# A change to a kernel

A Trainium2 kernel in Tile. Each change is traced through the code before it is run; then its result is given, and at the end why.

## The inputs

From the reference program:

~~~python
D_MODEL = 1024
BATCH = 1
SEQ = 1024
DEPTH = 1
MEM_LEN = 256
D_MIX = D_MODEL
D_SGU = D_MIX // 2
SGU_HEADS = 4
SGU_HEAD_DIM = D_SGU // SGU_HEADS
CHUNK = 128
D_RWKV = D_MIX - D_SGU
RWKV_HEAD_DIM = 64
RWKV_HEADS = D_RWKV // RWKV_HEAD_DIM
DECAY_LORA = 64
ICL_LORA = 64
C_SGU = 3 * D_SGU
C_RWKV = 4 * D_RWKV + DECAY_LORA + ICL_LORA
C_IN = C_SGU + C_RWKV
XATTN_HEADS = 4
XATTN_HEAD_DIM = D_MODEL // XATTN_HEADS
RMS_EPS = 1e-6
LN_EPS = 1e-5
GN_EPS = 64e-5
kernel_name = 'hybrid_sgu_rwkv7_memxattn'
_first_inputs = setup_inputs
~~~

The reference program's inputs, by name, type and shape:

~~~text
x: float32 [1, 1024, 1024]
mem: float32 [1, 256, 1024]
ln_mix_g: float32 [1, 1024]
w_in: float32 [1, 1024, 3712]
sgu_ln_g: float32 [1, 512]
sgu_ln_b: float32 [1, 512]
sgu_ws: float32 [1, 4, 128, 128]
sgu_bs: float32 [1, 4, 128]
sgu_out_g: float32 [1, 512]
rw_mu: float32 [1, 2176]
rw_w0: float32 [1, 512]
rw_w2: float32 [1, 64, 512]
rw_a0: float32 [1, 512]
rw_a2: float32 [1, 64, 512]
rw_k_k: float32 [1, 512]
rw_k_a: float32 [1, 512]
rw_r_k: float32 [1, 8, 64]
rw_gn_g: float32 [1, 512]
rw_gn_b: float32 [1, 512]
w_out: float32 [1, 1024, 1024]
ln_x_g: float32 [1, 1024]
ln_mem_g: float32 [1, 1024]
w_q: float32 [1, 1024, 1024]
w_kv: float32 [1, 1024, 2048]
w_o: float32 [1, 1024, 1024]
ln_f_g: float32 [1024]
~~~

## The kernel

This version passes the check below. Parts that the changes do not touch are left out, as marked.

~~~python
from contextlib import ExitStack, nullcontext
import math
from itertools import chain
import concourse.bass as bass
import concourse.tile as tile
from concourse import mybir
from concourse._compat import with_exitstack
F32 = mybir.dt.float32
F32R = mybir.dt.float32r
AF = mybir.ActivationFunctionType
ALU = mybir.AluOpType
AX = mybir.AxisListType
PSUM = bass.MemoryType.PSUM
DRAM = bass.MemoryType.DRAM
P = 128
T = 1024
KT = 8
HT = 512
C = 64
NC = HT // C
NPAIR = 4
LOGA = math.exp(-0.5)
SHIFT = 19.4
W_RAW = 3
QC = 4
NRA = 3
W_Y1 = (0.0, 0.03)
W_G = (0.01, 0.18)
W_T0 = (0.28, 0.40)
W_Y0 = (0.55, 0.57)
W_T1 = (0.58, 0.68)
W_S = (0.64, 1.0)
W_E = (0.30, 0.98)
W_F = (0.08, 0.36)
W_C = (0.0, 1.0)
N_PROJ = (14, 28, 28)
W_HL = 3
N_KV = (11, 14)
N_AHEAD = 3
N_X = 3
P_RAW = 4
P_HL = 2
LAG = 2
W_KF = (0, 0.858)
W_VF = (0.5, 1.1)
W_TH = (0.454, 0.7)
W_TP = (0.874, 0.894)
W_X0 = (0.072, 1.092)
W_X1 = (0.0, 1.0)
CST = {}
_o = 0
for _n, _w in (("ident", 128), ("blk", 128), ("blk2", 2), ("mask_r", 64), ("mask_a", 64),
               ("m16", 64), ("m32", 64), ("causal", 128), ("ones", 128),
               ("id16", 256), ("rmask", 512)):
    CST[_n] = (_o, _w)
    _o += _w
CST_W = _o
CST_1 = CST["id16"][0]
VEC = {}
# ... lines 60 to 64 left out
VEC_W = _o
@with_exitstack
def tile_hybrid_block(ctx: ExitStack, tc: tile.TileContext, x, xT, mem, memT, cst_d, vec_d, w_sv, w_blk, w2_d, a2_d,
                      wsT_d, bs_d, w_out_d, w_qT_d, w_kv_d, w_o_d, lnf_d, out):
    nc = tc.nc
    const = ctx.enter_context(tc.tile_pool(name="const", bufs=1))
    big = ctx.enter_context(tc.tile_pool(name="big", bufs=1))
    wp = ctx.enter_context(tc.tile_pool(name="wp", bufs=1))
    psA = ctx.enter_context(tc.tile_pool(name="psA", bufs=3, space=PSUM))
    psB = ctx.enter_context(tc.tile_pool(name="psB", bufs=1, space=PSUM))
    psC = ctx.enter_context(tc.tile_pool(name="psC", bufs=1, space=PSUM))
    dram = ctx.enter_context(tc.tile_pool(name="dram", bufs=1, space=DRAM))
    def mm_ps():
        return psA.tile([P, 512], F32, name="mm")
    def co_ps():
        return psB.tile([P, 512], F32, name="co", bufs=2)
    def cb_ps():
        return psB.tile([P, 512], F32, name="cb")
    def ce_ps():
        return psB.tile([P, 512], F32, name="co", bufs=2)
    cst = const.tile([P, CST_1], F32, name="cst")
    vec = const.tile([P, VEC_W], F32, name="vec")
    nc.sync.dma_start(out=vec, in_=vec_d)
    def cs_(n):
        o, w = CST[n]
        return cst[:, o:o + w]
    def vc(n, i):
        o, _ = VEC[n]
        return vec[:, o + i:o + i + 1]
    def vcs(n):
        o, w = VEC[n]
        return vec[:, o:o + w]
    ident = cs_("ident")
    ones = cs_("ones")
    mhalf = const.tile([P, 16], F32, name="mhalf")
    nc.gpsimd.memset(mhalf, -0.5)
    shiftp = const.tile([P, 2], F32, name="shiftp")
    nc.gpsimd.memset(shiftp[:, 0:1], SHIFT)
    nc.gpsimd.memset(shiftp[:, 1:2], -SHIFT)
    warm = const.tile([P, 1], F32, name="warm")
    nc.scalar.activation(out=warm, in_=shiftp[:, 0:1], func=AF.Square)
    der = const.tile([P, 17 + 7 * 4], F32, name="der")
# ... lines 107 to 112 left out
    s_r = const.tile([P, 8], F32, name="s_r")
    mr = const.tile([P, 2], F32, name="mr")
    mbc = const.tile([P, 256], F32, name="mbc")
    y_scr = dram.tile([KT, P, T], F32, name="y_scr")
    kv_scr = dram.tile([16, P, 256], F32, name="kv_scr")
    def rsqrt_small(dst, src, scale, eps, pool):
        n = src.shape[-1] if len(src.shape) == 2 else None
        t = pool.tile([P, 16], F32, name="rs_t")[:, 0:n]
        nc.vector.tensor_scalar(out=t, in0=src, scalar1=scale, scalar2=eps, op0=ALU.mult, op1=ALU.add)
        nc.gpsimd.tensor_tensor(out=dst, in0=t, in1=mhalf[:, 0:n], op=ALU.pow)
    def split(hi, lo, src, eng=None):
        nc.scalar.copy(out=hi, in_=src)
        (eng or nc.vector).tensor_tensor(out=lo, in0=src, in1=hi.bitcast(F32), op=ALU.subtract)
    def fetch(src, shape):
        raw = wp.tile(shape, F32, name="w_raw", bufs=W_RAW)
        nc.sync.dma_start(out=raw, in_=src)
        return raw
    def halves(raw, shape, eng=None):
        hi = wp.tile(shape, F32R, name="w_hi", bufs=W_HL)
        lo = wp.tile(shape, F32R, name="w_lo", bufs=W_HL)
        split(hi, lo, raw, eng)
        return hi, lo
    def load_split(src, shape, eng=None):
        return halves(fetch(src, shape), shape, eng)
    def load_blk(src, eng=None):
        return [load_split(src[:, 4 * g:4 * g + 4, :], [P, 4, P], eng) for g in range(2)]
    def mm3(ps, lh, ll, rh, rl, first, last):
        nc.tensor.matmul(ps, lh, rh, start=first, stop=False)
        nc.tensor.matmul(ps, lh, rl, start=False, stop=False)
        nc.tensor.matmul(ps, ll, rh, start=False, stop=last)
    def col_sum(st, i, src):
        for j in range(2):
            nc.tensor.matmul(st[64 * j:64 * j + 64, 2 * i:2 * i + 2], src[:, 64 * j:64 * j + 64], ones[:, 0:2],
                             start=True, stop=True)
    def col_rstd(r, st, n, scale, eps, pool):
        rsqrt_small(r, st[:, 0:2 * n:2], scale, eps, pool)
    def bcast_cols(r, n, ps, pool):
        bc = pool.tile([P, 4, P], F32, name="st_bc")
        nc.scalar.copy(out=bc[:, 0:n, :], in_=r.unsqueeze(2).broadcast_to([P, n, P]))
        for i in range(n):
            nc.tensor.transpose(out=ps[:, i * P:(i + 1) * P], in_=bc[:, i, :], identity=ident)
    xh = [big.tile([P, T], F32R, name=f"xh{k}", tag=f"big0{k}") for k in range(KT)]
    xl = [big.tile([P, T], F32R, name=f"xl{k}", tag=f"big1{k}") for k in range(KT)]
    def weave(streams):
        order = sorted((lo + (hi - lo) * (i + 0.5) / max(n, 1), j)
                       for j, (g, n, lo, hi) in enumerate(streams) for i in range(n))
        for _, j in order:
            next(streams[j][0], None)
    def drain(g):
        for _ in g:
            pass
    sgv = ctx.enter_context(ExitStack())
    sv_p = sgv.enter_context(tc.tile_pool(name="sgv", bufs=1))
    vh = sv_p.tile([P, KT, 512], F32R, name="vh")
    vl = sv_p.tile([P, KT, 512], F32R, name="vl")
    vn = sv_p.tile([P, 8, 512], F32, name="vn")
    def v_tile(i):
        ps = mm_ps()
# ... lines 171 to 175 left out
        vg = sv_p.tile([P, 512], F32, name="vg", bufs=2)
        nc.scalar.activation(out=vg, in_=ps, func=AF.Gelu)
        st = sv_p.tile([P, 6], F32, name="bst", bufs=2)
        mv = sv_p.tile([P, 2], F32, name="bmv", bufs=2)
        nc.vector.bn_stats(out=st, in_=vg)
        nc.vector.bn_aggr(out=mv, in_=st)
        rs = sv_p.tile([P, 1], F32, name="brs", bufs=2)
# ... lines 183 to 186 left out
    with tc.tile_pool(name="pre", bufs=1) as pre:
        mh = pre.tile([P, KT, 256], F32R, name="mh")
        ml = pre.tile([P, KT, 256], F32R, name="ml")
        def p_fetch(b, g):
            if g == 0:
                return fetch(w_kv_d[b][:, 0:4, :], [P, 4, P])
            raw = pre.tile([P, 4, P], F32, name="p_raw", bufs=P_RAW)
            nc.sync.dma_start(out=raw, in_=w_kv_d[b][:, 4:8, :])
            return raw
        def p_halves(raw, g):
            if g == 0:
                return halves(raw, [P, 4, P])
            hi = pre.tile([P, 4, P], F32R, name="p_hi", bufs=P_HL)
            lo = pre.tile([P, 4, P], F32R, name="p_lo", bufs=P_HL)
            split(hi, lo, raw)
            return hi, lo
        xr = [[None] * 4, [None] * 4]
        def x_load(h, k2):
            xr[h][k2] = t = pre.tile([P, 2, HT], F32, name=f"xr{h}{k2}", tag=f"xr{k2}")
            nc.sync.dma_start(out=t, in_=xT[:, 2 * k2:2 * k2 + 2, h * HT:(h + 1) * HT])
        mraw = [pre.tile([P, 4, 256], F32, name=f"mraw{g}", tag=f"xr{2 + g}") for g in range(2)]
        raws = []
        for g in range(2):
            for i in range(2):
                nc.sync.dma_start(out=mraw[g][:, 2 * i:2 * i + 2, :], in_=memT[:, 4 * g + 2 * i:4 * g + 2 * i + 2, :])
                if i == 0:
                    raw = wp.tile([P, 4, P], F32, name="w_raw", bufs=W_RAW)
# ... lines 214 to 216 left out
        for kk in range(KT):
# ... lines 218 to 221 left out
            if kk % 4 == 0:
                kv0s.append(halves(raws[kk // 4], [P, 4, P]))
        def kv_gen(b, hl=None):
            ps = mm_ps()
            for g in range(2):
# ... lines 227 to 248 left out
        def kv_evac(b):
            ps = pend[b]
            pend[b] = kv = pre.tile([P, 256], F32, name="kv", bufs=3)
            nc.scalar.copy(out=kv, in_=ps[:, 0:256])
        def kv_store(b):
            nc.sync.dma_start(out=kv_scr[b], in_=pend.pop(b))
        def x_half(h):
            ts = slice(h * HT, (h + 1) * HT)
            acc = []
            for k2 in range(4):
                sq = pre.tile([P, 2, HT], F32, name="sq", bufs=3)
# ... lines 260 to 272 left out
            xs = pre.tile([P, 4], F32, name="xs")
# ... lines 274 to 286 left out
        def v_weights():
            for k in range(KT):
                split(vh[:, k, :], vl[:, k, :], fetch(w_sv[:, k, :], [P, 512]))
                yield
# ... lines 291 to 317 left out
    def z_block(b, evac):
        for _ in z_gen(b, evac):
            pass
    with tc.tile_pool(name="sgu", bufs=1) as sg_p:
        mst = sg_p.tile([P, 2], F32, name="mst")
        for i in range(2):
            mt = sg_p.tile([P, T], F32, name="ut", bufs=2)
# ... lines 325 to 334 left out
        wsm = sg_p.tile([P, 4, P], F32, name="wsm")
        nc.sync.dma_start(out=wsm, in_=wsT_d)
        nc.vector.tensor_tensor(out=wsm, in0=wsm, in1=cs_("causal").unsqueeze(1).broadcast_to([P, 4, P]), op=ALU.mult)
        bsb = sg_p.tile([P, 4, P], F32, name="bsb")
        nc.sync.dma_start(out=bsb, in_=bs_d.unsqueeze(0).broadcast_to([P, 4, P]))
        w1 = co_ps()
        nc.tensor.matmul(w1, ones, wsm.rearrange("p h t -> p (h t)"), start=True, stop=True)
# ... lines 342 to 344 left out
        acc = sg_p.tile([P, T], F32, name="acc")
        for j in range(4):
            ut = sg_p.tile([P, T], F32, name="ut", bufs=2)
            q = sg_p.tile([P, T], F32, name="q", bufs=2)
            sg = sg_p.tile([P, T], F32, name="sg", bufs=2)
            def u_evac(h, ps, ut=ut):
                nc.scalar.activation(out=ut[:, h * HT:(h + 1) * HT], in_=ps, func=AF.Gelu)
            def g_evac(h, ps, sg=sg):
                th = sg_p.tile([P, HT], F32, name="gth", bufs=2)
                nc.scalar.activation(out=th, in_=ps, func=AF.Tanh, scale=0.5)
                nc.vector.scalar_tensor_tensor(out=sg[:, h * HT:(h + 1) * HT], in0=th, scalar=1.0, in1=ps,
                                               op0=ALU.add, op1=ALU.mult)
            z_block(j, u_evac)
            z_block(4 + j, g_evac)
            for h in range(2):
                ts = slice(h * HT, (h + 1) * HT)
                sv = co_ps()
                for c in range(4):
# ... lines 363 to 365 left out
                nc.vector.scalar_tensor_tensor(out=qq.rearrange("p (c t) -> p c t", c=4),
                                               in0=sv.rearrange("p (c t) -> p c t", c=4), scalar=vc("s_lng", j),
                                               in1=bsb[:, j, :].unsqueeze(1).broadcast_to([P, 4, P]),
                                               op0=ALU.mult, op1=ALU.add)
                nc.vector.tensor_tensor(out=qq, in0=qq, in1=ut[:, ts], op=ALU.mult)
                if j == 0:
                    nc.scalar.activation(out=acc[:, ts], in_=qq, func=AF.Square)
                else:
                    sq = sg_p.tile([P, HT], F32, name="ssq", bufs=2)
# ... lines 375 to 378 left out
            nc.sync.dma_start(out=y_scr[j], in_=q)
        st = co_ps()
        for i in range(8):
            col_sum(st, i, acc[:, i * P:(i + 1) * P])
        col_rstd(s_r, st, 8, 1.0 / 512, 1e-6, sg_p)
    sgv.close()
    with tc.tile_pool(name="rw", bufs=1) as rw:
        cst2 = rw.tile([P, CST_W - CST_1], F32, name="cst2")
        nc.sync.dma_start(out=cst2, in_=cst_d[:, CST_1:CST_W])
        id16 = cst2[0:64, 0:256].rearrange("p (a b) -> p a b", a=16)
        rmask = cst2[:, 256:768]
        st_d = [rw.tile([P, P], F32, name=f"stdiag{i}") for i in range(2)]
        ab_d = [rw.tile([P, P], F32, name=f"abdiag{i}") for i in range(2)]
        for t in st_d + ab_d:
            nc.gpsimd.memset(t, 0.0)
        nt_scr = [dram.tile([2, 2, QC, C + 1, C], F32, name=f"nt_scr{i}") for i in range(2)]
        t_img = [dram.tile([2, 2, QC, C + 1, C], F32, name=f"t_img{i}") for i in range(2)]
        zero = rw.tile([P, 520], F32, name="zero", tag="E")
        nc.gpsimd.memset(zero, 0.0)
        for d in t_img:
            nc.sync.dma_start(out=bass.AP(tensor=d.tensor, offset=d.offset, ap=[[520, P], [1, 520]]), in_=zero)
        def diag(d):
            return bass.AP(tensor=d.tensor, offset=d.offset, ap=[[16 * C + 16, 64], [C, 16], [1, 16]])
        whi = [rw.tile([P, 512], F32R, name=f"whi{i}") for i in range(2)]
        wlo = [rw.tile([P, 512], F32R, name=f"wlo{i}") for i in range(2)]
        for i, wd in enumerate((w2_d, a2_d)):
            raw = rw.tile([P, 512], F32, name="lraw", tag="th1")
            nc.sync.dma_start(out=raw[0:64], in_=wd)
            nc.sync.dma_start(out=raw[64:128], in_=wd)
            nc.scalar.copy(out=whi[i], in_=raw)
            rows = slice(64 * i, 64 * i + 64)
            nc.gpsimd.memset(wlo[i][64 - 64 * i:128 - 64 * i].bitcast(F32), 0.0)
            nc.vector.tensor_tensor(out=wlo[i][rows], in0=raw[rows], in1=whi[i][rows].bitcast(F32), op=ALU.subtract)
        carry = {}
        def shift_evac(b, h, ps, dst):
            t1 = rw.tile([P, HT + 1], F32, name="t1")
            if h == 0:
                nc.gpsimd.memset(t1[:, 0:1], 0.0)
            else:
                nc.gpsimd.tensor_copy(out=t1[:, 0:1], in_=carry[b])
            nc.scalar.activation(out=t1[:, 1:HT + 1], in_=ps, func=AF.Copy, scale=vc("mu", b))
            if h == 0:
                carry[b] = rw.tile([P, 1], F32, name="carry", bufs=2)
                nc.gpsimd.tensor_copy(out=carry[b], in_=t1[:, HT:HT + 1])
            nc.vector.scalar_tensor_tensor(out=dst, in0=ps, scalar=d_mu[:, b:b + 1], in1=t1[:, 0:HT],
                                           op0=ALU.mult, op1=ALU.add)
        def gate(dst):
            th = rw.tile([P, HT], F32, name="gth", tag="t1")
            nc.scalar.activation(out=th, in_=dst, func=AF.Tanh, scale=0.5)
            nc.vector.scalar_tensor_tensor(out=dst, in0=th, scalar=1.0, in1=dst, op0=ALU.add, op1=ALU.mult)
        halves_u = [dict(p=i // 2, h=i % 2) for i in range(2 * NPAIR)]
        quarters = [dict(u=halves_u[i // 2]) for i in range(4 * NPAIR)]
        def z_evac(p, w):
            def ev(h, ps):
                u = halves_u[2 * p + h]
                u["rkvg"[w]] = dst = rw.tile([P, HT], F32, name="z" + "rkvg"[w], bufs=(5, 2, 3, 3)[w])
                shift_evac(1 + 4 * p + w, h, ps, dst)
                if w == 3:
                    gate(dst)
            return ev
        def z_stream(blocks, then):
            num = lambda pw: 9 + 4 * pw[0] + pw[1]
            nxt = load_blk(w_blk[num(blocks[0])])
            for n, pw in enumerate(blocks):
                cur, nxt, raws = nxt, [], []
                for h in range(2):
                    ps = mm_ps()
                    ts = slice(h * HT, (h + 1) * HT)
                    for kk in range(KT):
                        hi, lo = cur[kk // 4]
                        mm3(ps, hi[:, kk % 4, :], lo[:, kk % 4, :], xh[kk][:, ts], xl[kk][:, ts], kk == 0, kk == 7)
                        i = 8 * h + kk
                        if n + 1 < len(blocks):
                            if i in (1, 2):
                                raws.append(fetch(w_blk[num(blocks[n + 1])][:, 4 * i - 4:4 * i, :], [P, 4, P]))
                            if i in (8, 12):
                                nxt.append(halves(raws[len(nxt)], [P, 4, P]))
                        elif i == 12:
                            next(then)
                        if kk < 7:
                            yield
                    z_evac(*pw)(h, ps)
                    yield
        zwa = rw.tile([P, T], F32, name="zwa", tag="bk")
        z_block(8, lambda h, ps: shift_evac(0, h, ps, zwa[:, h * HT:(h + 1) * HT]))
        lstk = []
        for i in range(2):
            f = rw.tile([64, T], F32, name="lf", tag="ra", bufs=NRA)
            stk = rw.tile([P, T], F32R, name=f"lstk{i}")
            if i == 0:
                nc.scalar.activation(out=f, in_=zwa[0:64], func=AF.Tanh)
            else:
                nc.scalar.copy(out=f, in_=zwa[64:128])
            rh, rl = slice(64 * i, 64 * i + 64), slice(64 - 64 * i, 128 - 64 * i)
            nc.scalar.copy(out=stk[rh], in_=f)
            src = zwa[64:128] if i else f
            nc.vector.tensor_tensor(out=stk[rl], in0=src, in1=stk[rh].bitcast(F32), op=ALU.subtract)
            lstk.append(stk)
        c3 = lambda t: t.rearrange("p (c t) -> p c t", t=C)
        flat = lambda t: t.rearrange("p c t -> p (c t)")
        R = (slice(0, 64), slice(64, 128))
        state = {"i": 0}
        def elementwise(u):
            p, h = u["p"], u["h"]
            r, k = u["r"], u["k"]
            ts = slice(h * HT, (h + 1) * HT)
            pc = slice(p * P, (p + 1) * P)
            if h == 0:
                rkb = rw.tile([P, P], F32, name="rkb")
                nc.vector.tensor_scalar(out=rkb, in0=cs_("blk"), scalar1=vc("r_k", p), scalar2=0.5,
                                        op0=ALU.mult, op1=ALU.mult)
                state["rkb"] = rkb
            th = []
            for i in range(2):
# ... lines 493 to 495 left out
                t = rw.tile([P, HT], F32, name=f"th{i}")
                nc.scalar.activation(out=t, in_=ps, func=AF.Tanh, scale=0.5, bias=(d_w0, d_a0)[i][:, p:p + 1])
                th.append(t)
            thw, tha = th
            yield
            nc.vector.tensor_scalar(out=thw, in0=thw, scalar1=0.5, scalar2=0.5, op0=ALU.mult, op1=ALU.add)
            cs = rw.tile([P, HT], F32, name="cs")
            nc.vector.tensor_tensor_scan(out=cs, data0=rmask, data1=thw, initial=0.0, op0=ALU.mult, op1=ALU.add)
            kk = rw.tile([P, HT], F32, name="kk")
            nc.scalar.activation(out=kk, in_=k, func=AF.Copy, scale=vc("k_k", p))
            sq = thw
            nc.scalar.activation(out=sq, in_=kk, func=AF.Square)
            yield
            E = rw.tile([P, NC, C + 1], F32, name="E")
            nc.gpsimd.memset(E[:, :, 0:1], math.exp(SHIFT))
            nc.scalar.activation(out=E[:, :, 1:C + 1], in_=c3(cs), func=AF.Exp, scale=-LOGA, bias=shiftp[:, 0:1])
            dc = rw.tile([P, NC], F32, name="dc", bufs=3)
# ... lines 513 to 516 left out
            for i in range(4):
                for j in range(2):
                    nc.tensor.matmul(n2[R[j], 2 * i:2 * i + 2], sq[:, i * P + C * j:i * P + C * j + C], cs_("blk2"),
                                     start=True, stop=True)
            dn = rw.tile([P, 8], F32, name="dn")
            nc.vector.tensor_scalar(out=dn, in0=n2[:, 0:8], scalar1=1e-24, scalar2=-2.0, op0=ALU.max, op1=ALU.mult)
            nc.vector.reciprocal(out=dn, in_=dn)
            yield
            ra = rw.tile([P, NC, 2, C], F32, name="ra", bufs=NRA)
            nc.vector.tensor_tensor(out=ra[:, :, 0, :], in0=c3(r), in1=E[:, :, 1:C + 1], op=ALU.mult)
            nc.vector.tensor_tensor(out=ra[:, :, 1, :], in0=c3(kk), in1=E[:, :, 0:C], op=ALU.mult)
            db = sq
            nc.scalar.copy(out=db.rearrange("p (i c) -> p i c", i=8), in_=dn.unsqueeze(2).broadcast_to([P, 8, 64]))
            dps = ce_ps()
            for i in range(4):
                nc.tensor.transpose(out=dps[:, i * P:(i + 1) * P], in_=db[:, i * P:(i + 1) * P], identity=ident)
            yield
            nc.vector.scalar_tensor_tensor(out=kk, in0=tha, scalar=1.0, in1=kk, op0=ALU.add, op1=ALU.mult)
            nc.vector.tensor_tensor(out=kk, in0=kk, in1=cs, op=ALU.mult)
            bk = rw.tile([P, NC, 2, C], F32, name="bk")
            nc.vector.tensor_tensor(out=bk[:, :, 0, :], in0=c3(kk), in1=c3(dps), op=ALU.mult)
            yield
            nc.vector.tensor_scalar(out=tha, in0=tha, scalar1=d_ka[:, p:p + 1], scalar2=d_1ka[:, p:p + 1],
# ... lines 540 to 549 left out
        def grams(i):
            u = halves_u[i]
            ra, bk = u["ra"], u["bk"]
            m_r = cs_("mask_r").unsqueeze(1).broadcast_to([P, QC, C])
            m_a = cs_("mask_a").unsqueeze(1).broadcast_to([P, QC, C])
            ns, ti = nt_scr[i % 2], t_img[i % 2]
            for j in range(2):
                gr = rw.tile([P, QC, 2, C], F32, name="gr", bufs=4)
                an = rw.tile([P, QC, C], F32, name="an", bufs=2)
                nt1 = rw.tile([P, QC, C], F32, name="nt1", bufs=2)
                ak1 = rw.tile([P, QC, C], F32, name="ak1", bufs=2)
                pss = [co_ps().rearrange("p (c x t) -> p c x t", c=QC, x=2) for _ in range(2)]
                for c in range(QC):
                    cc = QC * j + c
                    for hh, x in ((0, 0), (1, 1), (0, 1), (1, 0)):
                        nc.tensor.matmul(pss[hh][R[x], c, :, :], bk[R[hh], cc, x, :], ra[R[hh], cc, :, :],
                                         start=True, stop=True)
                for hh in (1, 0):
                    ps = pss[hh]
                    if hh == 0:
                        nc.vector.tensor_tensor(out=an, in0=ps[:, :, 1, :], in1=m_a, op=ALU.mult)
                    else:
                        nc.vector.tensor_tensor(out=nt1[64:128], in0=ps[0:64, :, 1, :], in1=m_a[0:64], op=ALU.mult)
                        nc.vector.tensor_tensor(out=ak1[64:128], in0=ps[64:128, :, 1, :], in1=m_a[64:128], op=ALU.mult)
                    nc.sync.dma_start(out=ns[j, hh, :, 0:C, :].rearrange("c s t -> s c t"), in_=(an, nt1)[hh][R[hh]])
                    nc.vector.tensor_tensor(out=gr[:, :, hh, :], in0=ps[:, :, 0, :], in1=m_r, op=ALU.mult)
                    yield
                quarters[2 * i + j].update(gr=gr, ntl=(an, nt1), akl=(an, ak1))
                if j == 0:
                    L, X = [flat(t)[0:64].rearrange("p (s t) -> p s t", s=16) for t in (ak1, nt1)]
            nc.sync.dma_start(out=L, in_=diag(ns))
            nc.vector.tensor_tensor(out=X, in0=L.rearrange("p s t -> p t s"), in1=id16, op=ALU.add)
            for s in range(1, 15):
                m = 15 - s
                tmp = rw.tile([64, 56], F32, name="xtmp", bufs=2)[:, 0:m * s].rearrange("p (a b) -> p a b", a=m)
                nc.vector.tensor_tensor(out=tmp, in0=L[:, s, s + 1:16].unsqueeze(2).broadcast_to([64, m, s]),
                                        in1=X[:, s, 0:s].unsqueeze(1).broadcast_to([64, m, s]), op=ALU.mult)
                nc.vector.tensor_tensor(out=X[:, s + 1:16, 0:s], in0=X[:, s + 1:16, 0:s], in1=tmp, op=ALU.add)
            nc.sync.dma_start(out=diag(ti), in_=X)
            u["t16"] = t16 = rw.tile([P, NC, C], F32, name="t16")
            for j in range(2):
                for hh in range(2):
                    nc.sync.dma_start(out=t16[R[hh], QC * j:QC * j + QC, :],
                                      in_=ti[j, hh, :, 0:C, :].rearrange("c s t -> s c t"))
            yield
        def turn(n):
            q, u = quarters[n], quarters[n]["u"]
            bk, c0 = u["bk"], QC * (n % 2)
            avt = rw.tile([P, QC, P], F32, name="avt", bufs=3)
            bkt = rw.tile([P, QC, P], F32, name="bkt", bufs=3)
            ps = co_ps().rearrange("p (c x) -> p c x", c=4)
            for i in range(2):
                nc.tensor.transpose(out=ps[:, i, :], in_=u["v"][:, C * c0 + i * P:C * c0 + (i + 1) * P], identity=ident)
            for j in range(2):
                nc.scalar.copy(out=avt[64:128, j::2, :], in_=ps[R[j], 0:2, :])
            yield
            ps = co_ps().rearrange("p (c x) -> p c x", c=QC)
            for c in range(QC):
                nc.tensor.transpose(out=ps[:, c, :], in_=bk[:, c0 + c, :, :], identity=ident)
            nc.scalar.copy(out=bkt, in_=ps)
            q.update(avt=avt, bkt=bkt)
            yield
        def solve(i):
            u, qs = halves_u[i], quarters[2 * i:2 * i + 2]
            t16 = u["t16"]
            of = lambda key, hh, c, rows: qs[c // QC][key][hh][rows, c % QC, :]
            def pair_mm(ps, fl, fr):
                ps = ps.rearrange("p (c t) -> p c t", c=NC)
                for c in range(NC):
                    for hh in range(2):
                        nc.tensor.matmul(ps[R[hh], c, :], fl(hh, c), fr(hh, c), start=True, stop=True)
                return ps
            tt = rw.tile([P, NC, C], F32, name="tt", bufs=2)
            z = rw.tile([P, NC, C], F32, name="zz")
            akv = rw.tile([P, NC, C], F32, name="akv", bufs=2)
            mk = lambda m: cs_(m).unsqueeze(1).broadcast_to([P, NC, C])
            nc.vector.transpose(out=flat(tt), in_=flat(t16))
            ps = pair_mm(cb_ps(), lambda hh, c: of("ntl", hh, c, R[hh]), lambda hh, c: t16[R[hh], c, :])
            nc.vector.tensor_tensor(out=z, in0=ps, in1=mk("m16"), op=ALU.mult)
            yield
            ps = pair_mm(cb_ps(), lambda hh, c: tt[R[hh], c, :], lambda hh, c: z[R[hh], c, :])
            nc.vector.tensor_tensor(out=t16, in0=t16, in1=ps, op=ALU.add)
            nc.vector.transpose(out=flat(tt), in_=flat(t16))
            yield
            ps = pair_mm(cb_ps(), lambda hh, c: of("ntl", hh, c, R[hh]), lambda hh, c: t16[R[hh], c, :])
            pa = pair_mm(co_ps(), lambda hh, c: of("akl", hh, c, R[1]), lambda hh, c: qs[c // QC]["avt"][R[1], c % QC, R[hh]])
            nc.vector.tensor_tensor(out=z, in0=ps, in1=mk("m32"), op=ALU.mult)
            nc.scalar.copy(out=akv, in_=pa)
            yield
            ps = pair_mm(cb_ps(), lambda hh, c: z[R[hh], c, :], lambda hh, c: tt[R[hh], c, :])
            nc.vector.tensor_tensor(out=tt, in0=tt, in1=ps, op=ALU.add)
            u.update(tt=tt, akv=akv)
            yield
        def serial(i):
            u = halves_u[i]
            ra, dc, tt, akv = u["ra"], u["dc"], u["tt"], u["akv"]
            u["y"] = ytok = rw.tile([P, 4, P], F32, name="ytok", bufs=2)
            for c in range(NC):
                q = quarters[2 * i + c // QC]
                avt, bkt, cq = q["avt"], q["bkt"], c % QC
                first = i % 2 == 0 and c == 0
                last = i % 2 == 1 and c == NC - 1
                n = state["i"]
                state["i"] += 1
                dcc = dc[:, c:c + 1]
                s_old, s_new, ab = st_d[n % 2], st_d[(n + 1) % 2], ab_d[n % 2]
                us = psC.tile([P, 3, P], F32, name="us")
                yc = ytok[R[c % 2], c // 2, :]
                if first:
                    nc.gpsimd.memset(yc, 0.0)
                    for hh in range(2):
                        nc.vector.tensor_copy(out=ab[R[hh], R[hh]], in_=akv[R[hh], c, :])
                else:
                    nc.tensor.matmul(us[:, 0, :], ra[:, c, :, :], s_old, start=True, stop=True)
                    for hh in range(2):
                        nc.vector.tensor_tensor(out=ab[R[hh], R[hh]], in0=us[R[1], 0, R[hh]], in1=akv[R[hh], c, :],
                                                op=ALU.add)
                    nc.scalar.copy(out=yc, in_=us[R[0], 0, :])
                    if not last:
                        sd = rw.tile([P, P], F32, name="sd")
                        nc.scalar.activation(out=sd, in_=s_old, func=AF.Copy, scale=dcc)
                yield
                nc.tensor.matmul(us[:, 1, :], tt[:, c - c % 2:c - c % 2 + 2, :], ab, start=True, stop=True)
                nc.scalar.copy(out=avt[R[0], cq, :], in_=us[R[c % 2], 1, :])
                yield
                if not last:
                    nc.tensor.matmul(us[:, 2, :], bkt[:, cq, :], avt[:, cq, :], start=True, stop=True)
                    for h2 in R:
                        if first:
                            nc.vector.tensor_scalar(out=s_new[h2, h2], in0=us[h2, 2, h2], scalar1=dcc[h2],
                                                    scalar2=None, op0=ALU.mult)
                        else:
                            nc.vector.scalar_tensor_tensor(out=s_new[h2, h2], in0=us[h2, 2, h2], scalar=dcc[h2],
                                                           in1=sd[h2, h2], op0=ALU.mult, op1=ALU.add)
                yield
        def outputs(n):
            q, u = quarters[n], quarters[n]["u"]
            gr, avt = q["gr"], q["avt"]
            yps = psC.tile([P, 512], F32, name="yps")
            for c in range(QC):
                for hh in range(2):
                    o = P * (c // 2) + 64 * hh
                    nc.tensor.matmul(yps[R[c % 2], o:o + 64], gr[:, c, hh, :], avt[:, c, R[hh]], start=True, stop=True)
            yt = u["y"][:, 2 * (n % 2):2 * (n % 2) + 2, :]
            nc.vector.tensor_tensor(out=yt, in0=yt, in1=yps[:, 0:256].rearrange("p (c v) -> p c v", c=2), op=ALU.add)
            yield
        def finish(u):
            p, h, ytok = u["p"], u["h"], u["y"]
            ts = slice(h * HT, (h + 1) * HT)
            y8 = ytok.rearrange("p i (h v) -> p (i h) v", h=2)
            sm = rw.tile([P, 8], F32, name="gsm")
            nc.vector.tensor_reduce(out=sm, in_=y8, axis=AX.X, op=ALU.add)
            nc.vector.scalar_tensor_tensor(out=y8, in0=sm.unsqueeze(2).broadcast_to([P, 8, C]), scalar=-1.0 / C, in1=y8,
                                           op0=ALU.mult, op1=ALU.add)
            ysq = rw.tile([P, 8, C], F32, name="ysq")
            nc.scalar.activation(out=ysq, in_=y8, func=AF.Square)
            sv = rw.tile([P, 8], F32, name="gsv")
            nc.vector.tensor_reduce(out=sv, in_=ysq, axis=AX.X, op=ALU.add)
            rs = rw.tile([P, 8], F32, name="grs")
            rsqrt_small(rs, sv, 1.0 / C, 64e-5, rw)
            yield
            nc.vector.tensor_tensor(out=y8, in0=y8, in1=rs.unsqueeze(2).broadcast_to([P, 8, C]), op=ALU.mult)
            yield
            ps = psC.tile([P, 512], F32, name="yps")
            for i in range(4):
                nc.tensor.transpose(out=ps[:, i * P:(i + 1) * P], in_=ytok[:, i, :], identity=ident)
            yc = ysq.rearrange("p a b -> p (a b)")
            nc.scalar.activation(out=yc, in_=ps, func=AF.Identity, scale=d_gg[:, p:p + 1], bias=d_gb[:, p:p + 1])
            nc.vector.tensor_tensor(out=yc, in0=yc, in1=u["r"], op=ALU.add)
            nc.vector.tensor_tensor(out=yc, in0=yc, in1=u["g"], op=ALU.mult)
            nc.sync.dma_start(out=y_scr[4 + p][:, ts], in_=yc)
            done.add(2 * p + h)
            yield
# ... lines 723 to 725 left out
        def wo_part(j, k):
            g, nh = j // 2, j % 2
            wos[j, k] = wo = big.tile([P, 2, 512], F32R, name="wo", tag=f"big1{4 * nh + k}")
            split(wo[:, 0, :], wo[:, 1, :], fetch(w_out_d[:, 4 * g + k, nh * 512:nh * 512 + 512], [P, 512]))
        def out_proj(steps, ahead):
            def y_load(g, i):
                assert g == 0 or i // 4 + 6 in done
                ts = slice(i * P, (i + 1) * P)
                return load_split(y_scr[4 * g:4 * g + 4, :, ts].rearrange("k p t -> p k t"), [P, 4, P])
            if not h_all:
                for k in range(4):
                    wo_part(0, k)
            nxt = y_load(steps[0][0], steps[0][2])
            if not h_all:
                yield
                h_all.extend(big.tile([P, T], F32, name="h_all", tag=f"big0{i}") for i in range(8))
            for n, (g, nh, i) in enumerate(steps):
                j = 2 * g + nh
                ns = slice(nh * 512, nh * 512 + 512)
# ... lines 745 to 747 left out
                yh, yl = nxt
                if n + 1 < len(steps):
                    nxt = y_load(steps[n + 1][0], steps[n + 1][2])
                ps = mm_ps()
                for k in range(4):
# ... lines 753 to 755 left out
                if g == 0:
                    nc.vector.scalar_tensor_tensor(out=hv, in0=ps, scalar=s_r[:, i:i + 1], in1=hv,
                                                   op0=ALU.mult, op1=ALU.add)
                else:
                    nc.vector.tensor_tensor(out=hv, in0=hv, in1=ps, op=ALU.add)
                if (g, nh, i) in ahead:
# ... lines 762 to 769 left out
        proj = out_proj(steps_0, ahead)
        blocks = [(0, 2), (1, 0), (1, 1), (1, 2), (0, 3), (2, 0), (2, 1), (2, 2), (1, 3), (3, 0), (3, 1), (3, 2), (2, 3), (3, 3)]
        dense = chain(z_stream(blocks, proj), proj)
        NH = 2 * NPAIR
        none = iter(())
        n_dense = {-2: 16, 5: 16 + N_PROJ[0], 6: N_PROJ[1], 7: N_PROJ[2]}
        with tc.manual_schedule(engines={mybir.EngineType.PE}):
            for n in range(-2, NH):
                ok = lambda m: 0 <= m < NH
                streams = [(outputs(2 * n - 1) if ok(n - 1) else none, 1, *W_Y1),
                           (grams(n + 1) if ok(n + 1) else none, 5, *W_G),
                           (serial(n) if ok(n) else none, 3 * NC, *W_C),
                           (turn(2 * n + 2) if ok(n + 1) else none, 2, *W_T0),
                           (outputs(2 * n) if ok(n) else none, 1, *W_Y0),
                           (turn(2 * n + 3) if ok(n + 1) else none, 2, *W_T1),
                           (elementwise(halves_u[n + 2]) if ok(n + 2) else none, 7, *W_E),
                           (solve(n + 1) if ok(n + 1) else none, 4, *W_S),
                           (finish(halves_u[n - 1]) if ok(n - 1) else none, 3, *W_F)]
                weave(streams + [(dense, n_dense.get(n, 32), 0.0, 1.0)])
                for st in streams:
                    drain(st[0])
            weave([(outputs(2 * NH - 1), 1, 0.0, 0.0), (finish(halves_u[-1]), 3, 0.1, 0.5), (dense, 8, 0.0, 1.0)])
        drain(dense)
    with tc.tile_pool(name="tail", bufs=1) as tl:
        kp_h = tl.tile([P, KT, T], F32R, name="kp_h")
        kp_l = tl.tile([P, KT, T], F32R, name="kp_l")
        ktt = [tl.tile([P, 2, 4, 256], F32R, name=f"ktt{i}", tag=f"vp{3 - i}") for i in range(2)]
        def k_fold():
            for hp in range(2):
                kth, ktl = ktt[hp][:, 0], ktt[hp][:, 1]
                for j in range(2):
                    raw = fetch(kv_scr[4 * hp + 2 * j:4 * hp + 2 * j + 2].rearrange("b p m -> p b m"), [P, 2, 256])
                    nc.vector.tensor_tensor(out=raw, in0=raw, in1=mbc.unsqueeze(1).broadcast_to([P, 2, 256]), op=ALU.mult)
                    split(kth[:, 2 * j:2 * j + 2, :], ktl[:, 2 * j:2 * j + 2, :], raw)
                for dt in range(KT):
                    if dt % 2 == 0:
                        raw = tl.tile([P, 2, 4, P], F32, name="pr", bufs=3)
                        nc.sync.dma_start(out=raw, in_=w_qT_d[dt:dt + 2, :, 4 * hp:4 * hp + 4, :].rearrange("a p k c -> p a k c"))
                    hi = tl.tile([P, 4, P], F32R, name="p_hi", bufs=2)
                    lo = tl.tile([P, 4, P], F32R, name="p_lo", bufs=2)
                    split(hi, lo, raw[:, dt % 2])
                    ps = mm_ps()
                    for hh in range(2):
                        for k in range(2):
                            kk = 2 * hh + k
                            mm3(ps[:, 256 * hh:256 * hh + 256], hi[:, kk, :], lo[:, kk, :], kth[:, kk, :], ktl[:, kk, :],
                                k == 0, k == 1)
                            if kk == 1:
                                yield
                    ds = slice(512 * hp, 512 * hp + 512)
# ... lines 820 to 822 left out
                    yield
        weave([(out_proj(steps_1, ahead), 32, 0.0, 1.0), (k_fold(), 32, *W_KF)])
        lnf = tl.tile([P, T], F32, name="lnf", bufs=1)
        nc.sync.dma_start(out=lnf, in_=lnf_d.broadcast_to([P, T]))
        vp_h = [tl.tile([P, 2, T], F32R, name=f"vp_h{i}", tag=f"vp{i}") for i in range(4)]
        vp_l = [big.tile([P, T], F32R, name=f"vp_l{k}", tag=f"big1{k}") for k in range(KT)]
        def v_fold():
            for hd in range(4):
                vth = tl.tile([P, 2, 256], F32R, name="vth", tag="p_hi", bufs=2)
                vtl = tl.tile([P, 2, 256], F32R, name="vtl", tag="p_lo", bufs=2)
# ... lines 833 to 848 left out
        def row_rstd(src, junk, name):
            ss = tl.tile([P, 1], F32, name=name + "s", bufs=2)
            nc.scalar.activation(out=junk, in_=src, func=AF.Square, accum_out=ss)
            rs = tl.tile([P, 1], F32, name=name + "r", bufs=2)
            rsqrt_small(rs, ss, 1.0 / 1024, 1e-6, tl)
            return rs
        def transpose_split(src, pool, nh, nl, res):
            for g in range(2):
                ps = (co_ps, cb_ps)[g]()
                for k in range(4):
                    nc.tensor.transpose(out=ps[:, k * P:(k + 1) * P], in_=src[:, (4 * g + k) * P:(4 * g + k + 1) * P],
                                        identity=ident)
                hi = pool.tile([P, 512], F32R, name=nh, bufs=W_HL if pool is wp else 2)
                lo = pool.tile([P, 512], F32R, name=nl, bufs=W_HL if pool is wp else 2)
                split(hi, lo, ps, nc.vector)
                res += [(hi[:, k * P:(k + 1) * P], lo[:, k * P:(k + 1) * P]) for k in range(4)]
                yield
        def scores(i):
            hv = h_all[i]
            pr = tl.tile([P, T], F32, name="pr", bufs=3)
            rs = row_rstd(hv, pr, "h")
            sc = tl.tile([P, 1], F32, name="sc", bufs=2)
            nc.vector.tensor_scalar(out=sc, in0=rs, scalar1=1.0 / 16, scalar2=None, op0=ALU.mult)
            hT = hTs.pop(i)
            mx = tl.tile([P, 4], F32, name="mx", bufs=2)
            sm = tl.tile([P, 4], F32, name="sm", bufs=2)
# ... lines 875 to 895 left out
        def attend(i):
            hv = h_all[i]
            pT = pTs.pop(i)
            ss = tl.tile([P, 2], F32, name="fs", bufs=2)
            for nb in range(2):
# ... lines 901 to 907 left out
                junk = psC.tile([P, 512], F32, name="yps")
# ... lines 909 to 914 left out
            rs2 = tl.tile([P, 1], F32, name="fr", bufs=2)
# ... lines 916 to 925 left out
        def turn_h(i):
            hTs[i] = []
            return transpose_split(h_all[i], wp, "w_hi", "w_lo", hTs[i])
        def turn_p(i):
            pTs[i] = []
            return transpose_split(prs.pop(i), tl, "p_hi", "p_lo", pTs[i])
        def lead():
            for i in range(LAG):
                yield from turn_h(i)
                yield from scores(i)
# ... lines 936 to 947 left out
    def put(n, a):
        o, w = CST[n]
        c[:, o:o + w] = a
# ... lines 951 to 965 left out
def kernel(**inputs):
# ... lines 967 to 972 left out
    def kmaj(w):
        return cont(w.reshape(-1, P, w.shape[1]).transpose(1, 0, 2))
    def blocks(w):
        n = w.shape[1] // P
        return cont(w.reshape(-1, P, n, P).transpose(2, 1, 0, 3))
# ... lines 978 to 989 left out
    def put(n, v):
        o, w = VEC[n]
        vec[:, o:o + w] = v
# ... lines 993 to 1018 left out
    for n, v in ins.items():
        arrays[f"in_{n}"] = v
        args.append(nc.dram_tensor(f"in_{n}", v.shape, mybir.dt.from_np(v.dtype), kind="ExternalInput").ap())
    args.append(nc.dram_tensor("out_0", (T, T), F32, kind="ExternalOutput").ap())
# ... lines 1023 to 1027 left out
~~~

## The check

Each version is built for the chip and then run in the instruction-level simulator with its race detector on. The run must end, and the outputs must be finite and agree with the reference within bounds. A version can fail by a data race, a semaphore race, a deadlock, NaN or inf, wrong values, a read of memory that it has not written, or a refusal by the build. The simulator fills memory that was never written with NaN and refuses most reads of bytes that still belong to an earlier tile. Tile gives a tile its slot at its first write; tiles of one tag take their slots in the order in which the code first writes them, while other ready work may be reordered; a deadlock over slots is found when the kernel is built.

## Change 1, to the kernel above

~~~diff
--- before.py
+++ after.py
@@ -24,16 +24,24 @@
 W_RAW = 3
 QC = 4
 NRA = 3
-W_Y1 = (0.0, 0.03)
-W_G = (0.01, 0.18)
+W_Y1 = (0.0, 0.02)
+W_G = (0.0, 0.13)
 W_T0 = (0.28, 0.40)
-W_Y0 = (0.55, 0.57)
-W_T1 = (0.58, 0.68)
-W_S = (0.64, 1.0)
+W_Y0 = (0.56, 0.58)
+W_T1 = (0.60, 0.70)
+W_S = (0.72, 1.0)
 W_E = (0.30, 0.98)
 W_F = (0.08, 0.36)
-W_C = (0.0, 1.0)
-N_PROJ = (14, 28, 28)
+D_BIG = 0.685
+D_STEP = 0.235
+D_HOP = (1.2, 0.95, 1.3)
+D_G = (1.55, 0, 1.55, 0, 0)
+D_T = (0.23, 0.46)
+D_E = (1.0, 0, 0.8, 0.46, 0, 0, 0.87)
+D_Y = (0.85,)
+D_S = (1.3, 1.3, 2.2, 1.3)
+D_F = (0, 0, 0.46)
+N_PROJ = (14, 28, 36)
 W_HL = 3
 N_KV = (11, 14)
 N_AHEAD = 3
@@ -389,7 +397,8 @@
         rmask = cst2[:, 256:768]
         st_d = [rw.tile([P, P], F32, name=f"stdiag{i}") for i in range(2)]
         ab_d = [rw.tile([P, P], F32, name=f"abdiag{i}") for i in range(2)]
-        for t in st_d + ab_d:
+        z_buf = [rw.tile([P, NC, C], F32, name=f"zz{i}") for i in range(2)]
+        for t in st_d + ab_d + z_buf:
             nc.gpsimd.memset(t, 0.0)
         nt_scr = [dram.tile([2, 2, QC, C + 1, C], F32, name=f"nt_scr{i}") for i in range(2)]
         t_img = [dram.tile([2, 2, QC, C + 1, C], F32, name=f"t_img{i}") for i in range(2)]
@@ -501,7 +510,7 @@
             nc.vector.tensor_scalar(out=thw, in0=thw, scalar1=0.5, scalar2=0.5, op0=ALU.mult, op1=ALU.add)
             cs = rw.tile([P, HT], F32, name="cs")
             nc.vector.tensor_tensor_scan(out=cs, data0=rmask, data1=thw, initial=0.0, op0=ALU.mult, op1=ALU.add)
-            kk = rw.tile([P, HT], F32, name="kk")
+            kk = rw.tile([P, HT], F32, name="kk", tag="kk")
             nc.scalar.activation(out=kk, in_=k, func=AF.Copy, scale=vc("k_k", p))
             sq = thw
             nc.scalar.activation(out=sq, in_=kk, func=AF.Square)
@@ -620,24 +629,26 @@
                         nc.tensor.matmul(ps[R[hh], c, :], fl(hh, c), fr(hh, c), start=True, stop=True)
                 return ps
             tt = rw.tile([P, NC, C], F32, name="tt", bufs=2)
-            z = rw.tile([P, NC, C], F32, name="zz")
+            z1, z2 = z_buf
+            odd = lambda t: t.rearrange("p c (b k) -> p c b k", b=2)[:, :, :, 0:16]
             akv = rw.tile([P, NC, C], F32, name="akv", bufs=2)
-            mk = lambda m: cs_(m).unsqueeze(1).broadcast_to([P, NC, C])
+            mk = lambda m, w: cs_(m)[:, 0:w].unsqueeze(1).broadcast_to([P, NC, w])
             nc.vector.transpose(out=flat(tt), in_=flat(t16))
             ps = pair_mm(cb_ps(), lambda hh, c: of("ntl", hh, c, R[hh]), lambda hh, c: t16[R[hh], c, :])
-            nc.vector.tensor_tensor(out=z, in0=ps, in1=mk("m16"), op=ALU.mult)
-            yield
-            ps = pair_mm(cb_ps(), lambda hh, c: tt[R[hh], c, :], lambda hh, c: z[R[hh], c, :])
-            nc.vector.tensor_tensor(out=t16, in0=t16, in1=ps, op=ALU.add)
+            m16 = cs_("m16").rearrange("p (b k) -> p b k", b=2)[:, :, 0:16].unsqueeze(1).broadcast_to([P, NC, 2, 16])
+            nc.vector.tensor_tensor(out=odd(z1), in0=odd(ps), in1=m16, op=ALU.mult)
+            yield
+            ps = pair_mm(cb_ps(), lambda hh, c: tt[R[hh], c, :], lambda hh, c: z1[R[hh], c, :])
+            nc.vector.tensor_tensor(out=odd(t16), in0=odd(t16), in1=odd(ps), op=ALU.add)
             nc.vector.transpose(out=flat(tt), in_=flat(t16))
             yield
             ps = pair_mm(cb_ps(), lambda hh, c: of("ntl", hh, c, R[hh]), lambda hh, c: t16[R[hh], c, :])
             pa = pair_mm(co_ps(), lambda hh, c: of("akl", hh, c, R[1]), lambda hh, c: qs[c // QC]["avt"][R[1], c % QC, R[hh]])
-            nc.vector.tensor_tensor(out=z, in0=ps, in1=mk("m32"), op=ALU.mult)
+            nc.vector.tensor_tensor(out=z2[:, :, 0:32], in0=ps[:, :, 0:32], in1=mk("m32", 32), op=ALU.mult)
             nc.scalar.copy(out=akv, in_=pa)
             yield
-            ps = pair_mm(cb_ps(), lambda hh, c: z[R[hh], c, :], lambda hh, c: tt[R[hh], c, :])
-            nc.vector.tensor_tensor(out=tt, in0=tt, in1=ps, op=ALU.add)
+            ps = pair_mm(cb_ps(), lambda hh, c: z2[R[hh], c, :], lambda hh, c: tt[R[hh], c, :])
+            nc.vector.tensor_tensor(out=tt[:, :, 32:64], in0=tt[:, :, 32:64], in1=ps[:, :, 32:64], op=ALU.add)
             u.update(tt=tt, akv=akv)
             yield
         def serial(i):
@@ -664,13 +675,14 @@
                     for hh in range(2):
                         nc.vector.tensor_tensor(out=ab[R[hh], R[hh]], in0=us[R[1], 0, R[hh]], in1=akv[R[hh], c, :],
                                                 op=ALU.add)
-                    nc.scalar.copy(out=yc, in_=us[R[0], 0, :])
                     if not last:
                         sd = rw.tile([P, P], F32, name="sd")
                         nc.scalar.activation(out=sd, in_=s_old, func=AF.Copy, scale=dcc)
                 yield
                 nc.tensor.matmul(us[:, 1, :], tt[:, c - c % 2:c - c % 2 + 2, :], ab, start=True, stop=True)
                 nc.scalar.copy(out=avt[R[0], cq, :], in_=us[R[c % 2], 1, :])
+                if not first:
+                    nc.scalar.copy(out=yc, in_=us[R[0], 0, :])
                 yield
                 if not last:
                     nc.tensor.matmul(us[:, 2, :], bkt[:, cq, :], avt[:, cq, :], start=True, stop=True)
@@ -701,7 +713,7 @@
             nc.vector.tensor_reduce(out=sm, in_=y8, axis=AX.X, op=ALU.add)
             nc.vector.scalar_tensor_tensor(out=y8, in0=sm.unsqueeze(2).broadcast_to([P, 8, C]), scalar=-1.0 / C, in1=y8,
                                            op0=ALU.mult, op1=ALU.add)
-            ysq = rw.tile([P, 8, C], F32, name="ysq")
+            ysq = rw.tile([P, 8, C], F32, name="ysq", tag="kk")
             nc.scalar.activation(out=ysq, in_=y8, func=AF.Square)
             sv = rw.tile([P, 8], F32, name="gsv")
             nc.vector.tensor_reduce(out=sv, in_=ysq, axis=AX.X, op=ALU.add)
@@ -773,21 +785,47 @@
         NH = 2 * NPAIR
         none = iter(())
         n_dense = {-2: 16, 5: 16 + N_PROJ[0], 6: N_PROJ[1], 7: N_PROJ[2]}
+        def drive(steps, n_steps, others, n_big):
+            total = n_big * D_BIG + n_steps * D_STEP + sum(sum(o[1]) for o in others)
+            due = sorted(((lo + (hi - lo) * (i + 0.5) / len(d)) * total, j, c)
+                         for j, (_, d, lo, hi, _) in enumerate(others) for i, c in enumerate(d))
+            pace = 0.97 * total / (max(n_steps, 1) / 3 * (sum(D_HOP) + 3 * D_STEP))
+            t = ready = goal = 0.0
+            k = 0
+            while k < n_steps or due or n_big:
+                if k < n_steps and t >= ready:
+                    next(steps, None)
+                    t += D_STEP
+                    goal += pace * (D_HOP[k % 3] + D_STEP)
+                    ready = max(goal, t + D_HOP[k % 3])
+                    k += 1
+                elif due and due[0][0] <= t and k >= others[due[0][1]][4]:
+                    _, j, c = due.pop(0)
+                    next(others[j][0], None)
+                    t += c
+                elif n_big:
+                    next(dense, None)
+                    n_big -= 1
+                    t += D_BIG
+                else:
+                    t = min(([ready] if k < n_steps else []) + [d[0] for d in due[:1] if d[0] > t])
         with tc.manual_schedule(engines={mybir.EngineType.PE}):
             for n in range(-2, NH):
                 ok = lambda m: 0 <= m < NH
-                streams = [(outputs(2 * n - 1) if ok(n - 1) else none, 1, *W_Y1),
-                           (grams(n + 1) if ok(n + 1) else none, 5, *W_G),
-                           (serial(n) if ok(n) else none, 3 * NC, *W_C),
-                           (turn(2 * n + 2) if ok(n + 1) else none, 2, *W_T0),
-                           (outputs(2 * n) if ok(n) else none, 1, *W_Y0),
-                           (turn(2 * n + 3) if ok(n + 1) else none, 2, *W_T1),
-                           (elementwise(halves_u[n + 2]) if ok(n + 2) else none, 7, *W_E),
-                           (solve(n + 1) if ok(n + 1) else none, 4, *W_S),
-                           (finish(halves_u[n - 1]) if ok(n - 1) else none, 3, *W_F)]
-                weave(streams + [(dense, n_dense.get(n, 32), 0.0, 1.0)])
-                for st in streams:
-                    drain(st[0])
+                others = [(g(), d, *w, k) for on, g, d, w, k in (
+                    (ok(n - 1), lambda: outputs(2 * n - 1), D_Y, W_Y1, 0),
+                    (ok(n + 1), lambda: grams(n + 1), D_G, W_G, 0),
+                    (ok(n + 1), lambda: turn(2 * n + 2), D_T, W_T0, 0),
+                    (ok(n), lambda: outputs(2 * n), D_Y, W_Y0, 12),
+                    (ok(n + 1), lambda: turn(2 * n + 3), D_T, W_T1, 0),
+                    (ok(n + 2), lambda: elementwise(halves_u[n + 2]), D_E, W_E, 0),
+                    (ok(n + 1), lambda: solve(n + 1), D_S, W_S, 0),
+                    (ok(n - 1), lambda: finish(halves_u[n - 1]), D_F, W_F, 0)) if on]
+                steps = serial(n) if ok(n) else none
+                drive(steps, 3 * NC if ok(n) else 0, others, n_dense.get(n, 32))
+                for g, *_ in others:
+                    drain(g)
+                drain(steps)
             weave([(outputs(2 * NH - 1), 1, 0.0, 0.0), (finish(halves_u[-1]), 3, 0.1, 0.5), (dense, 8, 0.0, 1.0)])
         drain(dense)
     with tc.tile_pool(name="tail", bufs=1) as tl:
~~~

### Trace

1. Hunks in order.
   - Constants: new windows W_Y1, W_G, W_Y0, W_T1 and W_S. W_C is removed, D_* costs are added, and the last N_PROJ goes 28 to 36.
   - `z_buf`: two [128,8,64] tiles zz0 and zz1, zeroed on GpSimd.
   - `kk` gets tag "kk".
   - `solve`: z1, z2, `odd` views, a sliced `mk`, partial updates of t16 and tt.
   - `serial`: the `yc` copy moves from the first segment to the second (PSUM `us`, SBUF ytok).
   - `finish`: ysq takes tag "kk".
   - `drive` replaces `weave` in the main loop; `outputs(2n)` gets gate 12.

2. Space. One zz tile (2048 bytes per partition) becomes two, and ysq (8·64·4 = 2048) moves into the slot of kk (512·4 = 2048). The net change is zero. PSUM is unchanged: mm 3, co 2, cb 1, us 1, yps 1, which is 8 banks.

3. Does any reader of W_C remain? Its printed use was the `serial` entry of the removed `streams`, and the driver uses `n_steps` instead. The last `weave` takes literal windows.

4. Does `drive` terminate? With n=-2 there are no serial steps, so `max(n_steps, 1)` keeps `pace` finite. In the `else`, if k < n_steps then `ready` is in the list. If k = n_steps, the only gate (12) is met by 24, so the head of `due` must lie above t and is in the list. `min` is never given an empty list. Loop exit needs k = n_steps, `due` empty and n_big = 0.

5. Do cost lengths match yields? grams: 2·2+1 = 5; turn 2; outputs 1; solve 4; finish 3; serial 3 per chunk, 24. elementwise prints five yields and the rest is left out; the old weave gave 7, and `drain` takes any remainder.

6. Does gate 12 cover `outputs(2n)`? It reads avt and ytok columns 0:2, from chunks 0 to 3. Twelve calls complete those chunks, each avt and yc write being in a second segment. For outputs(2n+1), all 24 steps of the previous iteration precede it.

7. Ring tags under the new order; `due` is popped strictly in order, so a gated head holds everything behind it.
   - gr (4 slots): grams(n+1), j=1 reuses quarter 2n-1's slot. Its reader is due at 0.01 of the total; grams starts at 0.13·0.1 = 0.013. The reader comes first.
   - avt and bkt (3 slots): turn(2n+3), due 0.625, reuses quarter 2n. Its last readers are serial chunk 3 and outputs(2n) at 0.57, the latter after k ≥ 12.
   - bk (1 slot): elementwise writes it in segment 5 at 0.737; turn(2n+3) reads the old one at 0.675.
   - co (2 slots): turn at 0.625, dps at 0.64, turn again at 0.675. dps waits for bk, hence for that last turn, but the turn can take the bank its own first segment frees through ScalarE copies. No cycle.
   - t16, an, nt1, ak1: grams ends at 0.117, solve begins at 0.755, and solve is drained before the next grams.

8. Can the shared tag "kk" lock? finish runs at 0.127, 0.22 and 0.313; ysq ends in the DMA of the third part. elementwise first writes kk in its second segment, at 0.446. The kk of iteration n is drained before the ysq of n+1. Lifetimes do not interleave, so each first write waits only on earlier instructions. The last finish, after the loop, has no elementwise beside it.

9. Are z tiles generated in time? Dense steps per iteration stay 16, then 32, so each block still ends in its old iteration: (0,2) in n=-2, before turn(0) in n=-1; (1,0) and (1,1) in n=-1, before elementwise(2) in n=0.
   zk has two slots. At n=-1 the total is 35.6 and elementwise's last part is due at 33.2; by then about 11.5 of other cost has run, so dense step 32 can be issued before that part. Its evacuation reuses u1's k. If the left-out lines read k there, the evacuation waits for that read. The read follows almost at once, and one evacuation holds one of three mm banks, so TensorE is not blocked from reaching it.

10. Moved `yc` copy. Does the matmul into us[:,1,:] with `start=True` destroy us[:,0,:]? The Trainium skill's PSUM page says `first_mm` clears the bits, not the data, so columns 0:128 remain. The copy is a ScalarE read of a bank TensorE also writes; Tile orders same-bank accesses of two engines. The next chunk's `us` has one slot and waits for this copy. On `first`, slice 0 was never written and `if not first` skips it; the memset supplies yc.

11. Partial writes in solve. In t16 partition is row and free is column, since X is filled as `X[:, s + 1:16, 0:s]`, lower triangular. The 16-level product lives in odd block rows and even block columns: 0:16 and 32:48, exactly `odd`. The other columns of z1 are zero from the memset and never written again, and the matching columns of t16 need no change. At the 32 level z sits in rows 32:64, columns 0:32, which z2 writes. z2ᵀ·tt is (T·z)ᵀ, nonzero only in columns 32:64, which are added. The mask tables are left out; the algebra requires this support.

12. Legality. odd(ps), odd(z1) and odd(t16) have free dims 8, 2, 16; the m16 view has steps 0, 32, 1, three pairs, within the three 3-D patterns the Trainium skill gives for `tensor_tensor`. Each instruction has one PSUM input and writes fp32 SBUF. Writes to z1 in the next solve follow this solve's matmuls by tracked dependencies.

13. N_PROJ of 36 pushes projection further at n=7. The assertion `i // 4 + 6 in done` depends on steps_0 and the yields of out_proj, which are left out. finish(6) completes at 0.313 of n=7, early. The order of the g=1 loads cannot be seen, and no printed line shows the assertion failing.

14. Weighing: no printed fault. The riskiest new access is ysq sharing kk's single slot, closed by the windows 0.313 against 0.446 and `drain(g)`. What remains is the unseen projection order. The forecast is that it passes.

Verdict before the run: it passes the check (chance of passing: 82 in 100).

### Result

The version passed the check. It also gave the right result on a Trainium2 chip.

## Why change 1 passed

A near version read memory that it had not written, or went out of bounds:

~~~text
RuntimeError: Attempt to read data for sbuf tensor avt_6386 (id: 939) accessed memory that's potentially conflicting with
  - avt_5369 (line 607, id: 793)
~~~

From that version to this one (the hunks that bear on the fault; one other is left out):

~~~diff
--- before.py
+++ after.py
@@ -35,5 +35,5 @@
 D_BIG = 0.685
 D_STEP = 0.235
-D_HOP = (1.45, 1.1, 1.5)
+D_HOP = (1.2, 0.95, 1.3)
 D_G = (1.55, 0, 1.55, 0, 0)
 D_T = (0.23, 0.46)
@@ -42,5 +42,5 @@
 D_S = (1.3, 1.3, 2.2, 1.3)
 D_F = (0, 0, 0.46)
-N_PROJ = (14, 28, 28)
+N_PROJ = (14, 28, 36)
 W_HL = 3
 N_KV = (11, 14)
@@ -800,5 +800,5 @@
                     ready = max(goal, t + D_HOP[k % 3])
                     k += 1
-                elif due and due[0][0] <= t:
+                elif due and due[0][0] <= t and k >= others[due[0][1]][4]:
                     _, j, c = due.pop(0)
                     next(others[j][0], None)
@@ -809,17 +809,17 @@
                     t += D_BIG
                 else:
-                    t = min(([ready] if k < n_steps else []) + [d[0] for d in due[:1]])
+                    t = min(([ready] if k < n_steps else []) + [d[0] for d in due[:1] if d[0] > t])
         with tc.manual_schedule(engines={mybir.EngineType.PE}):
             for n in range(-2, NH):
                 ok = lambda m: 0 <= m < NH
-                others = [(g(), d, *w) for on, g, d, w in (
-                    (ok(n - 1), lambda: outputs(2 * n - 1), D_Y, W_Y1),
-                    (ok(n + 1), lambda: grams(n + 1), D_G, W_G),
-                    (ok(n + 1), lambda: turn(2 * n + 2), D_T, W_T0),
-                    (ok(n), lambda: outputs(2 * n), D_Y, W_Y0),
-                    (ok(n + 1), lambda: turn(2 * n + 3), D_T, W_T1),
-                    (ok(n + 2), lambda: elementwise(halves_u[n + 2]), D_E, W_E),
-                    (ok(n + 1), lambda: solve(n + 1), D_S, W_S),
-                    (ok(n - 1), lambda: finish(halves_u[n - 1]), D_F, W_F)) if on]
+                others = [(g(), d, *w, k) for on, g, d, w, k in (
+                    (ok(n - 1), lambda: outputs(2 * n - 1), D_Y, W_Y1, 0),
+                    (ok(n + 1), lambda: grams(n + 1), D_G, W_G, 0),
+                    (ok(n + 1), lambda: turn(2 * n + 2), D_T, W_T0, 0),
+                    (ok(n), lambda: outputs(2 * n), D_Y, W_Y0, 12),
+                    (ok(n + 1), lambda: turn(2 * n + 3), D_T, W_T1, 0),
+                    (ok(n + 2), lambda: elementwise(halves_u[n + 2]), D_E, W_E, 0),
+                    (ok(n + 1), lambda: solve(n + 1), D_S, W_S, 0),
+                    (ok(n - 1), lambda: finish(halves_u[n - 1]), D_F, W_F, 0)) if on]
                 steps = serial(n) if ok(n) else none
                 drive(steps, 3 * NC if ok(n) else 0, others, n_dense.get(n, 32))
~~~

The easiest break is `outputs(2 * n)` being issued before `serial(n)` has filled its tile. `turn` writes only `avt[64:128, ...]`; the other half comes from `nc.scalar.copy(out=avt[R[0], cq, :], ...)` in each chunk's second segment. `outputs` reads `avt[:, c, R[hh]]` on all 128 partitions.

Here no dependency makes the read wait for a write issued after it, so issue order decides; this follows from the code. The gate `k >= others[due[0][1]][4]` with 12 = 3·QC keeps it.

The near version popped on `due[0][0] <= t` alone. By its constants the likely place is n = 7. Its total is 28·0.685 + 24·0.235 + 2·0.85 + 0.46 = 26.98, so `outputs(14)` falls due at 0.57·26.98 = 15.38. Chunk 3's second segment is the eleventh serial call, ready no earlier than 3·4.755 + 1.685 = 15.95. The early read meets bytes of the slot's previous owner, matching avt_6386 against avt_5369.

The new `D_HOP` and `N_PROJ` also help: due 18.5, ready floor 13.9. No run separates them from the gate.

The trace in hindsight. Step 6 decided it: gate 12 covers chunks 0 to 3, the place where the near version failed.

Step 6 is false in one clause: "each avt and yc write being in a second segment". For `first`, `nc.gpsimd.memset(yc, 0.0)` stands in the first segment; step 10 names that memset. The gate's sufficiency is unaffected.

Step 14 names "ysq sharing kk's single slot" as riskiest; the near run points to the early `avt` read instead, which step 6 had closed.

The recounted due points, 35.6, 33.2 and 11.5 hold. Steps 5, 9, 11 and 13 touched left-out lines (`elementwise`, mask tables, `steps_0`). The pass settles the mask support and the `done` assertion, but not the yield count of `elementwise`, since `drain` takes any remainder; the correct chip result supports the values.

To carry over. When a hand-written issue schedule replaces a fixed interleave, check for each consumer that the producer's calls are issued first, for example by a count gate, the order of the list or a drain, since an estimated time alone does not force it, and test the iteration with the least filler work.
